# A change to a kernel

A Trainium2 kernel in raw Bass. Each change is traced through the code before it is run; then its result is given, and at the end why.

## The inputs

From the reference program:

~~~python
D_MODEL = 1024
BATCH = 1
SEQ = 256
DEPTH = 2
MEM_LEN = 256
EPS = 1e-6
N_EVEN = (DEPTH + 1) // 2
N_ODD = DEPTH // 2
MLSTM_HEADS = 4
MLSTM_DQK = 64
MLSTM_DV = 128
MLSTM_CHUNK = 64
GATE_SOFTCAP = 15.0
SB_HEADS = 4
SB_DH = 128
SB_BLOCK = 128
GDN_HEADS = 8
GDN_DK = 128
GDN_DV = 128
GDN_CONV = 4
GDN_CHUNK = 64
XA_HEADS = 4
XA_DH = D_MODEL // XA_HEADS
D_FF = 4 * D_MODEL
ML_QK = MLSTM_HEADS * MLSTM_DQK
ML_V = MLSTM_HEADS * MLSTM_DV
SB_W = SB_HEADS * SB_DH
AB_SIZES = (ML_QK, ML_QK, ML_V, ML_V, MLSTM_HEADS, MLSTM_HEADS, SB_W, SB_W, SB_W)
AB_IN = sum(AB_SIZES)
AB_OUT = ML_V + SB_W
GDN_QK = GDN_HEADS * GDN_DK
GDN_VW = GDN_HEADS * GDN_DV
GDN_CONV_CH = 2 * GDN_QK + GDN_VW
C_SIZES = (GDN_CONV_CH, GDN_VW, GDN_HEADS, GDN_HEADS)
C_IN = sum(C_SIZES)
HEAD_DIM = 64
ROPE_DIM = HEAD_DIM // 4
ROPE_THETA = 500000.0
N_FOX_HEADS = 8
N_DSA_HEADS = 8
N_MOBA_HEADS = D_MODEL // HEAD_DIM
DSA_KV_RANK = 128
DSA_NOPE_DIM = HEAD_DIM - ROPE_DIM
DSA_V_DIM = HEAD_DIM
def setup_inputs(seed=0):
    out = dict(first_inputs(seed))
    for name, value in second_inputs(seed + 1).items():
        if name != "x":
            out[name + "_2"] = value
    return out
def setup_inputs(seed=0):
    import zlib
    import numpy as np
    out = dict(_drawn_inputs(seed))
    spreads = {}
    factors = {'ab_b_i': 8.0,
     'ab_head_gain': 5.139,
     'c_head_gain': 6.787,
     'xa_norm': 8.0,
     'mem_norm': 8.0,
     'attn_norm_2': 5.035,
     'ffn_norm_2': 4.976,
     'final_norm_2': 2.839,
     'g_ckv_2': 8.0,
     'conv_b_2': 8.0}
    for name, (base, spread) in spreads.items():
        noise = np.random.default_rng([zlib.crc32(name.encode()), seed]).standard_normal(out[name].shape)
        drawn = base * np.exp(spread * noise) if base else spread * noise
        out[name] = jnp.asarray(drawn.astype(out[name].dtype))
    for name, factor in factors.items():
        out[name] = (out[name] * factor).astype(out[name].dtype)
    return out
~~~

## The kernel

This version passes the check below. Parts that the changes do not touch are left out, as marked.

~~~python
from contextlib import ExitStack
import numpy as np
import concourse.bass as bass
from concourse import mybir
F32 = mybir.dt.float32
F32R = mybir.dt.float32r
I32 = mybir.dt.int32
ACT = mybir.ActivationFunctionType
ALU = mybir.AluOpType
AX = mybir.AxisListType.X
P = 128
T = 256
TT = T // P
D = 1024
C = D // P
EPS = 1e-6
BIG = 1e30
# ... lines 18 to 22 left out
BANKS = 4
ML_H, SB_H, GD_H, XA_H, FOX_H, DSA_H, IDX_H, MOBA_H = 4, 4, 8, 4, 8, 8, 4, 16
# ... lines 25 to 50 left out
CONSTS = {}
def _const_columns():
    at = 0
    for name, n in (("inv_freq", 1), ("eps", 1), ("zero", 1), ("ones", T), ("ident", P),
# ... lines 55 to 57 left out
        CONSTS[name] = (at, n)
        at += n
    return at
N_CONST = _const_columns()
SMALLS = {}
def _small_columns():
    at = 0
    for name, n in (("mix_norm", 2 * C), ("xa_norm", 2 * C), ("mem_norm", C), ("mlp_norm", 2 * C), ("final_norm", C),
# ... lines 66 to 72 stand in the diff
N_SMALL = _small_columns()
class Counts:
    def __init__(self, eng, sems):
        self.eng, self.sems, self.seen = eng, sems, {}
    def expect(self, name, n=1):
        self.seen[name] = self.seen.get(name, 0) + n
        return self.seen[name]
    def more(self, name, n=1):
        self.eng.wait_ge(self.sems(name), self.expect(name, n))
def build_program(nc, panels, consts_in, smalls_in, x_in, mem_in, pos_in, out):
    with ExitStack() as ctx:
        def sb(name, shape, dt=F32):
            return ctx.enter_context(nc.sbuf_tensor(name, shape, dt))
        sems = {}
        def sem(name):
            if name not in sems:
                sems[name] = ctx.enter_context(nc.semaphore(name))
            return sems[name]
# ... lines 91 to 103 left out
        scratch, mix_hi = sb_over("scratch", "mix_hi", [P, C, T], F32, F32R)
        mixT, mix_lo = sb_over("mixT", "mix_lo", [P, C, T], F32, F32R)
        WORK = 17208
        work, work_r = sb_over("work", "work_parts", [P, WORK], F32, F32R)
# ... lines 108 to 111 left out
        ps_act = ctx.enter_context(nc.psum_tensor("ps_act", [P, BANKS, 2 * T], F32))
        ps_dve = ctx.enter_context(nc.psum_tensor("ps_dve", [P, BANKS, 2 * T], F32))
        panel_here = [sem(f"panel_here{i}") for i in range(RING)]
        def const(name, rows=P):
            at, n = CONSTS[name]
            return consts[0:rows, at:at + n]
        def small(name, rows=P):
            at, n = SMALLS[name]
            return smalls[0:rows, at:at + n]
# ... lines 121 to 123 left out
        def area(at, *shape, of=None):
            n = int(np.prod(shape))
            assert at + n <= WORK, (at, shape)
            v = (of or work)[:, at:at + n]
            if len(shape) == 2:
                return v.rearrange("p (a b) -> p a b", b=shape[1])
            if len(shape) == 3:
                return v.rearrange("p (a b c) -> p a b c", b=shape[1], c=shape[2])
# ... lines 132 to 137 stand in the diff
        scores_sb = [area(SM + 512 * i, 2, T) for i in range(3)]
        probs_sb = [area(SM + 1536 + 512 * i, 2, T) for i in range(3)]
        probs_t = [area(SM + 3072 + 512 * i, 512) for i in range(2)]
        negmax = [area(SM + 4096 + 8 * i, 8) for i in range(3)]
# ... lines 142 to 162 left out
        gd_row = lambda i: mixT[0:GD_H, (4 + i) % C, :]
        qk_sq = [area(13312 + 512 * i, 2, T) for i in range(2)]
        conv_y = [sq[:, 2 * i:2 * i + 2, :] for i in range(4)]
        gd_gb = [scratch[:, 2 * i:2 * i + 2, :] for i in range(2)]
        gd_dec = [scratch[:, 4 + i, :].rearrange("p (c s) -> p c s", c=2) for i in range(2)]
        gd_eg = [scratch[:, 6, i * P:(i + 1) * P] for i in range(2)]
# ... lines 169 to 179 stand in the diff
        idx_r = [area(12032 + 512 * i, 2, T) for i in range(2)]
# ... lines 181 to 188 stand in the diff
        ff_gu = [area(11264 + 512 * i, 2, T) for i in range(4)]
        ff_y = [area(13312 + 256 * i, T) for i in range(4)]
        ff_s = [area(14336 + 256 * i, T) for i in range(4)]
        sel = const("sel", 8).rearrange("p (h c) -> p h c", h=8)
# ... lines 193 to 196 left out
        def _(sp):
# ... lines 198 to 210 left out
                    sp.wait_ge(sem("panels_used"), r * RING + (s + 1 - RING))
                    sp.dma_start(ring[:, s, :], panels[r * RING + s]).then_inc(panel_here[s], 16)
            for n in range(rounds * RING, N_PANELS):
                sp.wait_ge(sem("panels_used"), n + 1 - RING)
# ... lines 215 to 219 left out
        def _(pool):
            def low_part(s, n):
                pool.wait_ge(sem("hi_made"), n + 1)
                pool.tensor_tensor(ring_lo[:, s, :], ring[:, s, :], plain(ring_hi[:, s, :]),
                                   ALU.subtract).then_inc(sem("lo_made"), 1)
# ... lines 225 to 231 left out
        def _(pe):
            told = Counts(pe, sem)
            state = {"head": 0, "block": 0, "used": 0, "act": 0, "dve": 0}
            owner = {"act": [], "dve": []}
            def bank(who, freed_by):
                n = state[who]
                state[who] += 1
                if n >= BANKS:
                    name, value = owner[who][n - BANKS]
                    pe.wait_ge(sem(name), value)
                owner[who].append((freed_by, told.expect(freed_by)))
                return (ps_act if who == "act" else ps_dve)[:, n % BANKS, :]
            def mm(o, lhsT, rhs, start, stop, full=None):
                ins = pe.matmul(o, lhsT, rhs, start=start, stop=stop, skip_group_check=True)
                mark(ins, full)
# ... lines 247 to 250 left out
                    ins.then_inc(sem("panels_used"), 1)
                    state["used"] -= 1
            def flip(o, a, full=None):
                mark(pe.transpose(o, a, ident[0:a.shape[0], 0:a.shape[0]]), full)
# ... lines 255 to 265 left out
            def project(who, freed_by, src, k_chunks, m_tiles, need=None, skip=(), then=None, after=None):
                for m0 in range(0, m_tiles, 2):
                    o = bank(who, freed_by)
                    for m in range(m0, m0 + 2):
                        for k in range(k_chunks):
                            if need and m == 0:
                                need(k)
                            s, cols, ends = weights()
                            if m in skip:
                                state["used"] += ends
                                continue
                            last = k == k_chunks - 1 and (m == m0 + 1 or m + 1 in skip)
                            product(o[:, (m - m0) * T:(m - m0 + 1) * T], (ring_hi[:, s, cols], ring_lo[:, s, cols]),
                                    (src[0][:, k, :], src[1][:, k, :]), k == 0, k == k_chunks - 1,
                                    who if last else None, ends)
                    if then and m0 == 0:
                        then()
                    if after:
                        after(m0 // 2)
# ... lines 285 to 311 left out
            def pairs_of(name):
                def need(k):
                    if k % 2 == 0:
# ... lines 315 to 321 stand in the diff
                        scores(s, bank("dve", "smax"))
                    if 2 <= s < heads + 2:
                        h = s - 2
# ... lines 325 to 350 stand in the diff
                project_tokens("act", "mem_values", x_parts, 2)
                norm_sums(added=4)
                project_tokens("act", "mem_values", x_parts, 2)
                project("act", "act_out", x_parts, C, 8, need=pairs_of("normed"))
                pe.wait_ge(sem("act_out"), told.seen["act_out"])
                def scores(h, o):
                    for t in range(TT):
                        for c in range(2):
# ... lines 359 to 367 stand in the diff
                        then=lambda: norm_sums(added=4))
                project("dve", "resid", (h_hi, h_lo), FF // P, C, need=pairs_of("hidden"))
            def ffn():
                project("dve", "gate_up", x_parts, C, 2 * FF2_C, need=pairs_of("stream_parts"),
                        then=lambda: norm_sums(added=4))
                project("dve", "resid", (f_hi, f_lo), FF2_C, C, need=lambda k: told.more("ff_hidden"))
            def rotate(raw, at, made="act_out"):
                pe.wait_ge(sem(made), at)
# ... lines 376 to 378 left out
            def gates_ab():
                o = bank("dve", "gate_sums")
                w_if = small("w_if").rearrange("p (k c) -> p k c", k=C)
# ... lines 382 to 424 left out
            pe.wait_ge(sem("act_out"), sb_at)
# ... lines 426 to 437 left out
            pe.wait_ge(sem("act_out"), told.seen["act_out"])
# ... lines 439 to 455 left out
            project("dve", "resid", mix_parts, C, 8,
                    need=lambda k: told.more("mix_parts", 3 if k == 0 else 1) if k in (0, 2) else None)
# ... lines 458 to 482 left out
            for half in range(2):
# ... lines 484 to 530 left out
                pe.wait_ge(sem("t_ready"), told.seen["t_ready"])
                at = {}
# ... lines 533 to 537 left out
                for hh in range(HALF):
                    pe.wait_ge(sem("act_out"), at[hh])
# ... lines 540 to 542 left out
                for hh in range(HALF):
                    pe.wait_ge(sem("act_out"), at[hh])
# ... lines 545 to 548 left out
                for hh in range(HALF):
                    h = half * HALF + hh
                    pe.wait_ge(sem("act_out"), at[hh])
# ... lines 552 to 555 left out
                for g in range(2):
                    pe.wait_ge(sem("osq"), told.seen["osq"] - 2 + 2 * g)
# ... lines 558 to 565 left out
            def gates_even():
                o = bank("dve", "gate_sums")
                w_fi = small("w_fi").rearrange("p (k c) -> p k c", k=C)
# ... lines 569 to 580 left out
            pe.wait_ge(sem("act_out"), ckv_at)
            mm(bank("act", "rstd")[:, 0:T], ones, sq[:, 0, :], True, True, "act")
            project("act", "act_out", x_parts, C, 4)
            dq_at = told.seen["act_out"]
            pe.wait_ge(sem("roped"), told.seen["roped"])
            for t in range(TT):
                for i in range(2):
                    o = bank("act", "idx_relu")
                    r = slice(64 * i, 64 * i + 64)
                    for g in range(2):
# ... lines 591 to 642 stand in the diff
            for n in range(8):
                rotate((mo_q if n < 4 else mo_k)[:, 2 * (n % 4):2 * (n % 4) + 2, :], n + 1, "moba_qk")
# ... lines 645 to 659 stand in the diff
        def _(act):
            told = Counts(act, sem)
            state = {"n": 0, "norm": 0, "split": 0}
            said, last = {}, []
            def tell(ins, name):
                said[name] = said.get(name, 0) + 1
                ins.then_inc(sem(name), 1)
                last[:] = [name]
            def settle():
                if last:
                    act.wait_ge(sem(last[0]), said[last[0]])
            def step(ins):
                tell(ins, "act_step")
                settle()
# ... lines 674 to 679 left out
            def take():
                n = state["n"]
                state["n"] += 1
                settle()
                act.wait_ge(sem("act_full"), n + 1)
                return ps_act[:, n % BANKS, :]
            def copy_out(dst, scale=1.0, name="act_out", cols=2 * T, func=ACT.Copy):
                src = take()[:, 0:cols]
                if len(dst.shape) == 3:
                    src = src.rearrange("p (a b) -> p a b", b=dst.shape[2])
                tell(act.activation(dst, src, func, scale=scale), name)
# ... lines 691 to 698 left out
            def rsqrt(cols, mean):
                log_exp()
                o = take()
                r = rstd[:, state["norm"] % 2, 0:cols]
                state["norm"] += 1
                m = meansq[:, (state["norm"] - 1) % 2, 0:cols]
# ... lines 705 to 727 stand in the diff
                step(act.activation(dst, dst, ACT.Exp, scale=-1.0))
                return act.activation(dst, dst, ACT.Ln, bias=1.0)
            def memory_keys(l, start, stop):
                for p in range(start, stop):
                    reach(f"xk{l}", 2 * p + 1)
                    copy_out(xk[:, 2 * p:2 * p + 2, :], name="mem_keys")
            def xa(l):
                for p in range(4):
                    reach(f"xv{l}", 2 * p + 1)
                    if p == 2:
                        rsqrt(T, 1.0 / D)
                    copy_out(xv[:, :, p * T:(p + 1) * T], name="mem_values")
                for p in range(4):
# ... lines 741 to 747 stand in the diff
                rsqrt(T, 1.0 / D)
                for m in range(0, FF // P, 2):
                    reach(f"w1_{l}", m + 1)
                    told.more("relu")
                    settle()
                    step(act.activation(hT[:, m:m + 2, :], hT[:, m:m + 2, :], ACT.Square))
                    tell(act.activation(h_hi[:, m:m + 2, :], hT[:, m:m + 2, :], ACT.Copy), "hidden_hi")
# ... lines 755 to 775 left out
            for p, (dst, scale) in enumerate(drains):
# ... lines 777 to 789 left out
            drains = [(ml_q, {}), (ml_k, {"scale": 64 ** -0.5})]
            drains += [(ml_v[:, :, p * T:(p + 1) * T], {}) for p in range(2)]
            drains += [(ml_gate[:, 2 * p:2 * p + 2, :], {}) for p in range(2)]
            for s in range(SB_H + 2):
# ... lines 794 to 806 left out
                if s <= SB_H:
                    reach("ab_in", 15 + 2 * s)
                    copy_out(drains[s + 1][0], **drains[s + 1][1])
# ... lines 810 to 813 left out
            for h in range(ML_H):
                told.more("ml_d")
                for j in range(2):
                    ins = act.activation(ml_w[h % 2][:, j, :], ml_d[h % 2][:, j, :], ACT.Exp,
                                         bias=ab_cols[:, 4 * j + h:4 * j + h + 1])
# ... lines 819 to 872 left out
            for half in range(2):
                for s in range(HALF + 1):
                    if s < HALF:
                        h = half * HALF + s
                        told.more("gb")
                        for c in range(2):
                            act.activation(gd_dec[h % 2][:, c, :], gd_dec[h % 2][:, c, :], ACT.Exp,
                                           bias=gd_cols[:, 4 + c, h:h + 1])
                        act.activation(gd_eg[h % 2], gd_gb[h % 2][:, 0, P:T], ACT.Exp)
                        settle()
                        tell(act.activation(gd_kc[h % 2], gd_cols[:, 0, h:h + 1], ACT.Exp, scale=-1.0,
                                       bias=gd_gb[h % 2][:, 0, P - 1:P]), "decays")
# ... lines 885 to 938 left out
            tell(act.activation(ev[:, EV_CKV, :], o[:, 0:T], ACT.Copy), "act_out")
            rsqrt(T, 1.0 / P)
            for p in range(2):
                reach("even_in", 2 * p + 7)
                copy_out(ev[:, EV_DQ + 2 * p:EV_DQ + 2 * p + 2, :], scale=0.125)
            reach("even_in", 10)
            for i in range(4):
# ... lines 946 to 952 stand in the diff
            for p in range(2):
                reach("even_in", 2 * p + 15)
# ... lines 955 to 969 stand in the diff
            rsqrt(T, 1.0 / D)
            told.more("norm_columns", TT)
            for p in range(4):
# ... lines 973 to 982 stand in the diff
        @block.vector
        def _(dve):
            told = Counts(dve, sem)
            state = {"n": 0, "norm": 0}
            said, last = {}, []
            def tell(ins, name):
                said[name] = said.get(name, 0) + 1
                ins.then_inc(sem(name), 1)
                last[:] = [name]
            def settle():
                if last:
                    dve.wait_ge(sem(last[0]), said[last[0]])
            def step(ins):
                tell(ins, "dve_step")
                settle()
            def take():
                n = state["n"]
                state["n"] += 1
                settle()
                dve.wait_ge(sem("dve_full"), n + 1)
                return ps_dve[:, n % BANKS, :]
# ... lines 1004 to 1012 left out
            def spread(ap, n):
                return ap.rearrange("p (a b) -> p a b", a=1).broadcast_to((ap.shape[0], n, ap.shape[1]))
# ... lines 1015 to 1049 left out
                    tell(dve.tensor_tensor(xT[:, c:c + 2, :], xT[:, c:c + 2, :], o, ALU.add), "resid")
# ... lines 1051 to 1062 left out
            def mix_parts(drained):
                for c in range(0, C, 2):
                    if drained[c // 2]:
                        told.more("mix_out", drained[c // 2])
                    in_parts(mix_hi, mix_lo, mixT, slice(c, c + 2), "mix_parts")
            def mix_half(p0):
                for c in (2 * p0, 2 * p0 + 2):
                    in_parts(mix_hi, mix_lo, mixT, slice(c, c + 2), "mix_parts")
# ... lines 1071 to 1084 stand in the diff
                    if s:
                        h = s - 1
# ... lines 1087 to 1094 stand in the diff
                o = pair(take())
                dve.tensor_tensor(rope_tmp, o, spread(sinT[:, :], 2), ALU.mult)
                step(dve.tensor_tensor(raw, raw, spread(cosT[:, :], 2), ALU.mult))
                tell(dve.tensor_tensor(raw, raw, rope_tmp, ALU.add), "roped")
            def causal_mask(name):
                return pair(const(name))
            xa_gain, mlp_gain, ffn_gain = small("xa_norm"), small("mlp_norm"), small("ffn_norm_2")
# ... lines 1102 to 1108 stand in the diff
                f = spread(factors(T), 2)
                for m in range(0, FF // P + 2, 2):
                    if m < FF // P:
                        o = pair(take())
                        tell(dve.scalar_tensor_tensor(hT[:, m:m + 2, :], o, 0.0, f, ALU.max, ALU.mult), "relu")
                    if m:
                        cs = slice(m - 2, m)
# ... lines 1116 to 1119 left out
            def ffn(l, gain, add):
                f = spread(factors(T), 2)
                w = small("conv_w_2").rearrange("p (l m j) -> p l m j", l=2, j=3)[:, l]
                bias = small("conv_b_2")[:, l * FF2_C:(l + 1) * FF2_C]
# ... lines 1124 to 1190 left out
            tell(dve.tensor_copy(ab_cols[:, 0:8], take()[:, 0:8]), "cols")
# ... lines 1192 to 1272 left out
            tell(dve.tensor_scalar(gd_cols[:, 4:6, :], gd_cols[:, 0:2, :], -1.0, None, ALU.mult), "cols")
# ... lines 1274 to 1334 left out
            renorm(xT, small("final_norm"), "renewed")
            norm(small("attn_norm_2")[:, 0:C])
            r = lambda i: ev_rows[0:FOX_H, i, :]
            o = take()
            dve.tensor_copy(iw, o[:, T:T + 8].rearrange("p (a b) -> p a b", b=4))
            tell(dve.tensor_scalar(r(1), o[0:FOX_H, 0:T], small("b_fox_f_2", FOX_H), None, ALU.add), "gate_sums")
# ... lines 1341 to 1347 stand in the diff
            tell(dve.scalar_tensor_tensor(ckv_n, ev[:, EV_CKV, :], small("g_ckv_2"), f, ALU.mult, ALU.mult), "ckv")
            causal = causal_mask("causal")
            for i in range(4):
# ... lines 1351 to 1362 left out
            step(dve.scalar_tensor_tensor(idx_acc, idx_acc, 0.0625, causal, ALU.mult, ALU.add))
            for _ in range(TOPK // 8):
                for t in range(TT):
                    ins = dve.max(top8[:, t, :], idx_acc[:, t, :])
                step(ins)
                for t in range(TT):
                    ins = dve.match_replace(idx_acc[:, t, :], top8[:, t, :], idx_acc[:, t, :], -3e38)
# ... lines 1370 to 1380 stand in the diff
            for t in range(TT):
                ins = dve.tensor_tensor_reduce(mo_diag, f[:, t * P:(t + 1) * P], ident, 1.0, 0.0, ALU.mult,
                                               ALU.add, mo_norm[:, t:t + 1])
                tell(ins, "norm_columns")
                settle()
            for n in range(8):
                raw = (mo_q if n < 4 else mo_k)[:, 2 * (n % 4):2 * (n % 4) + 2, :]
                tell(dve.scalar_tensor_tensor(raw, pair(take()), 0.125 if n < 4 else 1.0, spread(f, 2), ALU.mult,
# ... lines 1389 to 1396 stand in the diff
def blocks_of(w):
    k, m = w.shape
    return w.reshape(k // P, P, m // P, P).transpose(2, 0, 1, 3).reshape(-1, P, P)
def columns(a):
    a = np.asarray(a)
    return a.reshape(-1, P).T
def feature_major(a):
    return np.ascontiguousarray(a.T.reshape(C, P, T).transpose(1, 0, 2))
def weight_stream(i):
    wi, e = i["ab_w_in"][0], i["w_in_even_2"][0]
    at = np.cumsum([0, 256, 256, 512, 512, 4, 4, 512, 512, 512])
    mq, mk, mv, mo, _, _, sq_, sk, sv = (wi[:, at[n]:at[n + 1]] for n in range(9))
    at = np.cumsum([0, 512, 512, 512, 8, 512, 128, 16, 256, 64, 4])
    fq, fk, fv, _, dq, ckv, kr, iq, ik, _ = (e[:, at[n]:at[n + 1]] for n in range(10))
# ... lines 1411 to 1424 left out
    parts = []
# ... lines 1426 to 1431 left out
def small_operands(i):
    s = np.zeros((P, N_SMALL), i["x"].dtype)
    def put(name, a):
        at, n = SMALLS[name]
        a = a.reshape(a.shape[0], -1)
        assert a.shape[1] == n, (name, a.shape)
        s[0:a.shape[0], at:at + n] = a
    for name in ("mix_norm", "xa_norm", "mem_norm", "mlp_norm", "final_norm", "attn_norm_2", "ffn_norm_2",
                 "final_norm_2", "ab_head_gain", "c_head_gain", "g_ckv_2", "conv_b_2"):
        put(name, columns(i[name]))
    put("c_conv_w", i["c_conv_w"][0].reshape(4, 24, P).transpose(2, 1, 0))
    put("conv_w_2", i["conv_w_2"].reshape(2, 3, FF2_C, P).transpose(3, 0, 2, 1))
    for name in ("ab_b_i", "ab_b_f", "c_a_log", "c_dt_bias", "b_fox_f_2"):
        put(name, i[name][0][:, None])
    w, e = i["ab_w_in"][0], i["w_in_even_2"][0]
    narrow = {"w_if": w[:, 1536:1544], "w_ba": i["c_w_in"][0][:, 4096:4112],
# ... lines 1448 to 1456 stand in the diff
    c = np.zeros((P, N_CONST), np.float32)
    def put(name, a):
        at, n = CONSTS[name]
        c[0:a.shape[0], at:at + n] = a.reshape(a.shape[0], n)
    i = np.arange(P)
    t = np.arange(T)
    put("ident", np.eye(P))
# ... lines 1464 to 1475 left out
    put("strict_t", np.where(first < other, 0.0, -BIG))
    put("strict01_t", np.where(first < other, 1.0, 0.0))
    levels = np.zeros((P, LEVELS, P))
    for k in range(LEVELS):
        s, q = i[:, None] >> k, i[None, :] >> k
        levels[:, k, :] = (s % 2 == 0) & (q == s + 1)
    put("levels_t", levels)
# ... lines 1483 to 1489 stand in the diff
        freq[base:base + 8, 0] = inv
    put("inv_freq", freq)
    put("eps", np.full((P, 1), EPS))
# ... lines 1493 to 1510 left out
~~~

## The check

Each version is built for the chip and then run in the instruction-level simulator with its race detector on. The run must end, and the outputs must be finite and agree with the reference within bounds. A version can fail by a data race, a semaphore race, a deadlock, NaN or inf, wrong values, a read of memory that it has not written, or a refusal by the build. The simulator fills memory that was never written with NaN and refuses most reads of bytes that still belong to an earlier tile.

## Change 1, to the kernel above

~~~diff
--- before.py
+++ after.py
@@ -66,7 +66,7 @@
                     ("attn_norm_2", 2 * C), ("ffn_norm_2", 2 * C), ("final_norm_2", C), ("ab_head_gain", ML_H),
                     ("c_head_gain", 1), ("c_conv_w", 24 * 4), ("conv_w_2", 2 * FF2_C * 3), ("conv_b_2", 2 * FF2_C),
                     ("g_ckv_2", 1), ("ab_b_i", 1), ("ab_b_f", 1), ("c_a_log", 1), ("c_dt_bias", 1), ("b_fox_f_2", 1),
-                    ("w_if", C * 8), ("w_ba", C * 16), ("w_fi", C * 12), ("w_uk_2", 4 * P), ("w_uv_2", DSA_H * 64)):
+                    ("w_if", C * 8), ("w_ba", C * 16), ("w_fi", C * 12), ("w_uk_2", DSA_H * 64), ("w_uv_2", DSA_H * 64)):
         SMALLS[name] = (at, n)
         at += n
     return at
@@ -132,6 +132,8 @@
             return v
         def pair(ap):
             return ap.rearrange("p (a b) -> p a b", b=T)
+        def spread_rows(ap):
+            return ap.rearrange("p (a b) -> p a b", a=1).broadcast_to((ap.shape[0], 2, ap.shape[1]))
         def plain(ap):
             return ap.bitcast(F32)
         SM = WORK - 8 * 512 - 48
@@ -169,11 +171,11 @@
         gd_kc = [scratch[:, 7, i:i + 1] for i in range(2)]
         ev = area(0, 17, T)
         EV_IQ, EV_IK, EV_KR, EV_CKV, EV_DQ, EV_FQ, EV_FK = 0, 2, 3, 4, 5, 9, 13
-        fv = area(4352, 2, 512)
-        qlat = area(5376, 8, T)
-        olat = area(7424, 8, T)
+        fv, dv = (area(4352 + 1040 * i, 2 * 8, 65) for i in range(2))
+        dk = area(6432, 4, T)
+        sel_r = area(7456, 8 * P, of=work_r)
+        rows_r = area(8480, T, of=work_r)
         ckv_n = area(9472, T)
-        ckv_tok = area(9728, 2, P)
         ev_rows = area(9984, 4, T)
         dsa_mask = area(11008, 2, T)
         idx_acc = area(11520, 2, T)
@@ -181,8 +183,15 @@
         iw = area(13056, 2, 4)
         top8 = area(13064, 2, 8)
         rope_tmp = sq[:, 2:4, :]
-        mo_q, mo_k, mo_v = area(0, 8, T), area(2048, 8, T), area(4096, 2, D)
-        mo_diag, mo_norm = area(6144, P), area(6144 + P, TT)
+        mo_q, mo_k, mo_v = area(0, 8, T), area(2048, 8, T), area(4096, 2 * 16, 65)
+        mo_diag, mo_norm = area(6176, P), area(6176 + P, TT)
+        AT = WORK - 3 * 1024 - 2 * 768 - 2 * T - 48
+        pair_scores = [area(AT + 1024 * i, 4, T) for i in range(3)]
+        pair_pt = [area(AT + 3072 + 768 * i, 2, 384) for i in range(2)]
+        pair_out = [area(AT + 4608 + T * i, T) for i in range(2)]
+        pair_max = [area(AT + 5120 + 8 * i, 8) for i in range(3)]
+        pair_rcp = [area(AT + 5144 + 8 * i, 8) for i in range(2)]
+        head_cols = {}
         xq, xk, xv = area(0, 8, T), area(2048, 8, T), area(4096, TT, D)
         h_hi, h_lo, hT = area(0, 32, T, of=work_r), area(8192, 32, T, of=work_r), area(8192, 32, T)
         f_hi, f_lo, ffT = area(0, FF2_C, T, of=work_r), area(5632, FF2_C, T, of=work_r), area(5632, FF2_C, T)
@@ -315,7 +324,7 @@
                         told.more(name)
                 return need
             x_parts, mix_parts = (x_hi, x_lo), (mix_hi, mix_lo)
-            def softmax_heads(heads, scores, values, causal=True, drained="mix_out"):
+            def softmax_heads(heads, scores, values):
                 at = {}
                 for s in range(heads + 3):
                     if s < heads:
@@ -325,26 +334,66 @@
                         o = bank("act", "act_out")
                         at[h] = told.seen["act_out"]
                         told.more("pnorm")
-                        blocks = [(0, 0, 0), (0, 1, P), (1, 1, T)] if causal else \
-                            [(k, t, k * T + t * P) for k in range(2) for t in range(2)]
+                        blocks = [(k, t, k * T + t * P) for k in range(2) for t in range(2)]
                         for n, (k, t, to) in enumerate(blocks):
                             flip(o[:, to:to + P], probs_sb[h % 3][:, t, k * P:(k + 1) * P],
                                  "act" if n == len(blocks) - 1 else None)
                     if s >= 3:
                         h = s - 3
                         pe.wait_ge(sem("act_out"), at[h])
-                        o = bank("act", drained)
+                        o = bank("act", "mix_out")
                         parts = values(h)
                         p = probs_t[h % 2]
-                        for n, (rows, to, v) in enumerate(parts):
+                        for n, (to, v) in enumerate(parts):
                             last = "act" if n == len(parts) - 1 else None
-                            mm(o[rows, to:to + T], v(0), p[:, 0:T], True, False)
-                            if causal:
-                                mm(o[rows, to + P:to + T], v(1), p[:, T:T + P], False, True, last)
-                            else:
-                                mm(o[rows, to:to + T], v(1), p[:, T:2 * T], False, True, last)
+                            mm(o[:, to:to + T], v(0), p[:, 0:T], True, False)
+                            mm(o[:, to:to + T], v(1), p[:, T:2 * T], False, True, last)
             def out_project():
                 project("dve", "resid", mix_parts, C, 8, need=pairs_of("mix_parts"))
+            def attend(name, pairs, keys, values, bias=None):
+                at = {}
+                feats = told.seen.get("mix_lo", 0)
+                for s in range(pairs + 4):
+                    if s < pairs:
+                        o = [bank("dve", "smax") for _ in range(2)]
+                        if bias:
+                            for i in range(2):
+                                bias(2 * s + i, o[i])
+                        for t in range(TT):
+                            n = (t + 1) * P
+                            for i in range(2):
+                                q, k = keys(s, slice(64 * i, 64 * i + 64))
+                                mm(o[i][:, t * T:t * T + n], q[:, t * P:(t + 1) * P], k[:, 0:n], not bias, True,
+                                   "dve" if t else None)
+                    if 2 <= s < pairs + 2:
+                        told.more("sexp")
+                        for i in range(2):
+                            o = bank("act", "act_out")
+                            for n, (k, t) in enumerate(((0, 0), (0, 1), (1, 1))):
+                                flip(o[:, n * P:(n + 1) * P], pair_scores[(s - 2) % 3][:, 2 * i + t, k * P:(k + 1) * P],
+                                     "act" if n == 2 else None)
+                        at[s - 2] = told.seen["act_out"]
+                    if 3 <= s < pairs + 3:
+                        p = s - 3
+                        pe.wait_ge(sem("act_out"), at[p])
+                        o = bank("dve", "head_scaled")
+                        for i in range(2):
+                            v, pt = values(2 * p + i), pair_pt[p % 2][:, i, :]
+                            a = o[:, i * 65:i * 65 + 65]
+                            mm(a, pt[:, 0:P], v[0], True, True)
+                            a = o[:, (2 + i) * 65:(2 + i) * 65 + 65]
+                            mm(a, pt[:, P:T], v[0], True, False)
+                            mm(a, pt[:, T:T + P], v[1], False, True, "dve" if i else None)
+                    if s >= 4:
+                        p = s - 4
+                        pe.wait_ge(sem("head_scaled"), told.seen["head_scaled"] - min(1, pairs + 3 - s))
+                        head_cols[name, p] = state["act"] % BANKS
+                        o = bank("act", "mix_lo")
+                        for t in range(TT):
+                            flip(o[:, t * P:(t + 1) * P], pair_out[p % 2][:, t * P:(t + 1) * P], "act" if t else None)
+                return feats
+            def out_project_chunks(feats):
+                project("dve", "resid", mix_parts, C, 8, need=lambda k: pe.wait_ge(sem("mix_lo"), feats + k + 1))
             def memory_keys(after=None):
                 project("act", "mem_keys", x_parts, C, 8, need=pairs_of("mem_parts"), after=after)
             def xa():
@@ -359,9 +408,9 @@
                             mm(o[:, t * T:(t + 1) * T], xq[:, 2 * h + c, t * P:(t + 1) * P], xk[:, 2 * h + c, :],
                                c == 0, c == 1, "dve" if t and c else None)
                 def values(h):
-                    return [(slice(0, P), c * T, lambda k, c=c: xv[:, k, h * T + c * P:h * T + (c + 1) * P])
+                    return [(c * T, lambda k, c=c: xv[:, k, h * T + c * P:h * T + (c + 1) * P])
                             for c in range(2)]
-                softmax_heads(XA_H, scores, values, causal=False)
+                softmax_heads(XA_H, scores, values)
                 out_project()
             def mlp():
                 project("dve", "relu", x_parts, C, FF // P, need=pairs_of("stream_parts"),
@@ -591,52 +640,33 @@
                         mm(o[:, g * T:(g + 1) * T], ev[r, EV_IQ + g, t * P:(t + 1) * P], ev[r, EV_IK, :], True,
                            True, "act" if g else None)
             told.more("ckv")
-            o = bank("act", "act_out")
-            for t in range(TT):
-                flip(o[:, t * P:(t + 1) * P], ckv_n[:, t * P:(t + 1) * P], "act" if t else None)
+            w_uk, w_uv = small("w_uk_2"), small("w_uv_2")
+            for g0 in range(0, 4, 2):
+                o = bank("dve", "dsa_keys")
+                for j in range(2):
+                    mm(o[:, j * T:(j + 1) * T], w_uk[:, (g0 + j) * P:(g0 + j + 1) * P], ckv_n, True, True,
+                       "dve" if j else None)
+            for k in range(2):
+                mm(bank("act", "act_out"), ckv_n[:, k * P:(k + 1) * P], w_uv, True, True, "act")
             project("act", "act_out", x_parts, C, 8)
             project_tokens("act", "act_out", x_parts, 2)
             rotate(ev[:, EV_DQ:EV_DQ + 2, :], dq_at)
             rotate(ev[:, EV_DQ + 2:EV_DQ + 4, :], dq_at)
             pe.wait_ge(sem("act_out"), told.seen["act_out"])
             told.more("gate_rows")
-            def half_rows(h):
-                return slice(64 * (h % 2), 64 * (h % 2) + 64)
-            def fox_scores(h, o):
-                r = half_rows(h)
-                for t in range(TT):
-                    n = (t + 1) * P
-                    mm(o[:, t * T:t * T + n], ev[r, EV_FQ + h // 2, t * P:(t + 1) * P],
-                       ev[r, EV_FK + h // 2, 0:n], True, False)
-                    mm(o[:, t * T:t * T + n], sel[0:FOX_H, h, :], ev_rows[0:FOX_H, 0, 0:n], False, True,
-                       "dve" if t else None)
-            softmax_heads(FOX_H, fox_scores, lambda h: [(half_rows(h), 0, lambda k: fv[:, k, h * 64:(h + 1) * 64])])
+            def fox_bias(h, o):
+                mm(o, sel_r[0:40, h * P:(h + 1) * P], spread_rows(rows_r[0:40, :]), True, False)
+            told.more("values_ones", 2)
+            told.more("sel_ready")
+            feats = attend("fox", FOX_H // 2,
+                           lambda p, r: (ev[r, EV_FQ + p, :], ev[r, EV_FK + p, :]),
+                           lambda h: [fv[:, k * 8 + h, :] for k in range(2)], bias=fox_bias)
             pe.wait_ge(sem("roped"), told.seen["roped"])
-            w_uk = small("w_uk_2").rearrange("p (g c) -> p g c", c=P)
-            w_uv = small("w_uv_2").rearrange("p (g c) -> p g c", c=64)
-            for i in range(2):
-                for g0 in range(0, 4, 2):
-                    o = bank("act", "act_out")
-                    r = half_rows(i)
-                    for j in range(2):
-                        mm(o[:, j * T:(j + 1) * T], w_uk[r, g0 + j, :], ev[r, EV_DQ + g0 + j, :], True, True,
-                           "act" if j else None)
-            pe.wait_ge(sem("act_out"), told.seen["act_out"])
-            def dsa_scores(h, o):
-                r = half_rows(h)
-                for t in range(TT):
-                    n = (t + 1) * P
-                    mm(o[:, t * T:t * T + n], qlat[:, h, t * P:(t + 1) * P], ckv_n[:, 0:n], True, False)
-                    mm(o[:, t * T:t * T + n], ev[r, EV_DQ + h // 2, t * P:(t + 1) * P], ev[r, EV_KR, 0:n],
-                       False, True, "dve" if t else None)
-            softmax_heads(DSA_H, dsa_scores, lambda h: [(slice(0, P), 0, lambda k: ckv_tok[:, k, :])], drained="act_out")
-            pe.wait_ge(sem("act_out"), told.seen["act_out"])
-            for g in range(4):
-                o = bank("act", "mix_out")
-                for i in range(2):
-                    mm(o[half_rows(i), 0:T], w_uv[:, 2 * g + i, :], olat[:, 2 * g + i, :], True, True,
-                       "act" if i else None)
-            out_project()
+            pe.wait_ge(sem("dsa_keys"), told.seen["dsa_keys"])
+            attend("dsa", DSA_H // 2,
+                   lambda p, r: (ev[r, EV_DQ + p, :], dk[r, p, :]),
+                   lambda h: [dv[:, k * 8 + h, :] for k in range(2)])
+            out_project_chunks(feats)
             ffn()
             project("dve", "moba_qk", x_parts, C, 16, need=pairs_of("stream_parts"),
                     then=lambda: norm_sums(added=4))
@@ -645,15 +675,11 @@
                 if n % 2:
                     project_tokens("act", "act_out", x_parts, 1)
             pe.wait_ge(sem("roped"), told.seen["roped"])
-            def moba_scores(h, o):
-                r = half_rows(h)
-                for t in range(TT):
-                    n = (t + 1) * P
-                    mm(o[:, t * T:t * T + n], mo_q[r, h // 2, t * P:(t + 1) * P], mo_k[r, h // 2, 0:n], True, True,
-                       "dve" if t else None)
-            softmax_heads(MOBA_H, moba_scores,
-                          lambda h: [(half_rows(h), 0, lambda k: mo_v[:, k, h * 64:(h + 1) * 64])])
-            out_project()
+            pe.wait_ge(sem("act_out"), told.seen["act_out"])
+            told.more("values_ones")
+            feats = attend("moba", MOBA_H // 2, lambda p, r: (mo_q[r, p, :], mo_k[r, p, :]),
+                           lambda h: [mo_v[:, k * 16 + h, :] for k in range(2)])
+            out_project_chunks(feats)
             ffn()
             norm_sums(added=3)
         @block.scalar
@@ -705,23 +731,35 @@
                 step(act.activation(m, o[:, 0:cols], ACT.Identity, bias=eps, scale=mean))
                 step(act.activation(r, m, ACT.Ln))
                 tell(act.activation(r, r, ACT.Exp, scale=-0.5), "rstd")
-            def softmax_heads(heads, causal, drain):
-                pt_cols = T + P if causal else 2 * T
+            def softmax_heads(heads, drain):
                 for s in range(heads + 3):
                     if s < heads:
                         told.more("smax")
                         for t in range(2):
-                            n = (t + 1) * P if causal else T
-                            ins = act.activation(probs_sb[s % 3][:, t, 0:n], scores_sb[s % 3][:, t, 0:n], ACT.Exp,
+                            ins = act.activation(probs_sb[s % 3][:, t, :], scores_sb[s % 3][:, t, :], ACT.Exp,
                                                  bias=negmax[s % 3][:, t:t + 1], accum_out=rowsum[s % 3][:, t:t + 1])
                         tell(ins, "sexp")
                     if 2 <= s < heads + 2:
-                        copy_out(probs_t[(s - 2) % 2][:, 0:pt_cols], cols=pt_cols)
+                        copy_out(probs_t[(s - 2) % 2], cols=2 * T)
                     if s >= 3:
                         drain(s - 3)
-            def head_out(h):
-                r = slice(64 * (h % 2), 64 * (h % 2) + 64)
-                tell(act.activation(mixT[r, h // 2, :], take()[r, 0:T], ACT.Copy), "mix_out")
+            def attend(pairs, chunk):
+                for s in range(pairs + 4):
+                    if s < pairs:
+                        told.more("pair_max")
+                        b = pair_scores[s % 3]
+                        for n in range(4):
+                            cols = P if n % 2 == 0 else T
+                            ins = act.activation(b[:, n, 0:cols], b[:, n, 0:cols], ACT.Exp,
+                                                 bias=pair_max[s % 3][:, 4 + n:5 + n])
+                        tell(ins, "sexp")
+                    if 2 <= s < pairs + 2:
+                        for i in range(2):
+                            copy_out(pair_pt[(s - 2) % 2][:, i, :], cols=T + P)
+                    if s >= 4:
+                        tell(act.activation(mix_hi[:, chunk + s - 4, :], take()[:, 0:T], ACT.Copy), "mix_hi")
+            def values_out(dst):
+                tell(act.activation(dst, take().rearrange("p (t h d) -> p t h d", t=2, d=64), ACT.Copy), "act_out")
             def logs(dst, src):
                 log_exp()
                 step(act.activation(dst, src, ACT.Abs))
@@ -741,7 +779,7 @@
                     reach(f"xq{l}", 2 * p + 1)
                     copy_out(xq[:, 2 * p:2 * p + 2, :], scale=(D // XA_H) ** -0.5)
                 reach(f"xo{l}")
-                softmax_heads(XA_H, False, lambda h: copy_out(mixT[:, 2 * h:2 * h + 2, :], name="mix_out"))
+                softmax_heads(XA_H, lambda h: copy_out(mixT[:, 2 * h:2 * h + 2, :], name="mix_out"))
                 squares(f"xo{l}", C, 4)
             def mlp(l):
                 reach(f"w1_{l}", 1)
@@ -946,7 +984,8 @@
                 if i >= 2:
                     told.more("idx_used")
                 copy_out(idx_r[i % 2], name="idx_relu", func=ACT.Relu)
-            copy_out(ckv_tok, cols=T)
+            for k in range(2):
+                copy_out(dv[:, 8 * k:8 * k + 8, 0:64])
             for p in range(2):
                 reach("even_in", 2 * p + 11)
                 copy_out(ev[:, EV_FQ + 2 * p:EV_FQ + 2 * p + 2, :], scale=0.125)
@@ -955,15 +994,11 @@
                 copy_out(ev[:, EV_FK + 2 * p:EV_FK + 2 * p + 2, :])
             for p in range(2):
                 reach("even_in", 2 * p + 19)
-                copy_out(fv[:, :, p * T:(p + 1) * T])
+                values_out(fv[:, :, 0:64].rearrange("p (t h) d -> p t h d", t=2)[:, :, 4 * p:4 * p + 4, :])
+            tell(act.activation(sel_r[0:40, :], const("sel", 40), ACT.Copy), "sel_ready")
             reach("even_out")
-            softmax_heads(FOX_H, True, head_out)
-            for i in range(2):
-                for g0 in range(0, 4, 2):
-                    copy_out(qlat[:, 2 * g0 + i:2 * g0 + i + 3:2, :])
-            softmax_heads(DSA_H, True, lambda h: copy_out(olat[:, h, :], cols=T))
-            for g in range(4):
-                copy_out(mixT[:, 4 + g, :], cols=T, name="mix_out")
+            attend(FOX_H // 2, 0)
+            attend(DSA_H // 2, 4)
             squares("even_out", C, 4)
             ffn(0)
             reach("odd_in", 1)
@@ -973,10 +1008,12 @@
                 reach("odd_in", 2 * p + 17)
                 o = pair(take())
                 for t in range(TT):
-                    ins = act.activation(mo_v[:, t, p * T:(p + 1) * T], o[:, t, :], ACT.Copy, scale=mo_norm[:, t:t + 1])
+                    ins = act.activation(mo_v[:, 16 * t + 4 * p:16 * t + 4 * p + 4, 0:64],
+                                         o[:, t, :].rearrange("p (h d) -> p h d", d=64), ACT.Copy,
+                                         scale=mo_norm[:, t:t + 1])
                 tell(ins, "act_out")
             reach("odd_out")
-            softmax_heads(MOBA_H, True, head_out)
+            attend(MOBA_H // 2, 0)
             squares("odd_out", C, 4)
             ffn(1)
             rsqrt(T, 1.0 / D)
@@ -1071,14 +1108,41 @@
             def mem_parts():
                 for c in range(0, C, 2):
                     in_parts(x_hi, x_lo, memn, slice(c, c + 2), "mem_parts")
-            def softmax_heads(heads, mask, causal=True):
+            def attend(name, pairs, mask, chunk):
+                for s in range(pairs + 5):
+                    if s < pairs:
+                        b, m = pair_scores[s % 3], pair_max[s % 3]
+                        for i in range(2):
+                            o = take()
+                            for t in range(2):
+                                n = (t + 1) * P
+                                ins = dve.tensor_tensor_reduce(b[:, 2 * i + t, 0:n], o[:, t * T:t * T + n],
+                                                               mask[:, t, 0:n], 1.0, -BIG, ALU.add, ALU.max,
+                                                               m[:, 2 * i + t:2 * i + t + 1])
+                            tell(ins, "smax")
+                        settle()
+                        tell(dve.tensor_scalar(m[:, 4:8], m[:, 0:4], -1.0, None, ALU.mult), "pair_max")
+                    if s >= 5:
+                        p = s - 5
+                        told.more("mix_hi")
+                        o = ps_act[:, head_cols[name, p], 0:T]
+                        tell(dve.tensor_tensor(mix_lo[:, chunk + p, :], o, plain(mix_hi[:, chunk + p, :]), ALU.subtract),
+                             "mix_lo")
+                    if 3 <= s < pairs + 3:
+                        p = s - 3
+                        o = take()[:, 0:260].rearrange("p (a b) -> p a b", b=65)
+                        f = pair_rcp[p % 2]
+                        step(dve.reciprocal(f[:, 0:4].rearrange("p (a b) -> p a b", b=1), o[:, :, 64:65]))
+                        tell(dve.tensor_tensor(pair_out[p % 2].rearrange("p (a b) -> p a b", b=64), o[:, :, 0:64],
+                                               f[:, 0:4].rearrange("p (a b) -> p a b", b=1).broadcast_to((P, 4, 64)),
+                                               ALU.mult), "head_scaled")
+            def softmax_heads(heads, mask):
                 for s in range(heads + 1):
                     if s < heads:
                         o = take()
                         b = scores_sb[s % 3]
                         for t in range(2):
-                            n = (t + 1) * P if causal else T
-                            ins = dve.tensor_tensor_reduce(b[:, t, 0:n], o[:, t * T:t * T + n], mask[:, t, 0:n], 1.0, -BIG,
+                            ins = dve.tensor_tensor_reduce(b[:, t, :], o[:, t * T:(t + 1) * T], mask[:, t, :], 1.0, -BIG,
                                                            ALU.add, ALU.max, rowsum_max[s % 3][:, t:t + 1])
                         step(ins)
                         tell(dve.tensor_scalar(negmax[s % 3][:, 0:2], rowsum_max[s % 3][:, 0:2], -1.0, None, ALU.mult), "smax")
@@ -1087,8 +1151,7 @@
                         told.more("sexp")
                         step(dve.reciprocal(rowsum[h % 3][:, 2:4], rowsum[h % 3][:, 0:2]))
                         for t in range(2):
-                            n = (t + 1) * P if causal else T
-                            ins = dve.tensor_scalar(probs_sb[h % 3][:, t, 0:n], probs_sb[h % 3][:, t, 0:n],
+                            ins = dve.tensor_scalar(probs_sb[h % 3][:, t, :], probs_sb[h % 3][:, t, :],
                                                     rowsum[h % 3][:, 2 + t:3 + t], None, ALU.mult)
                         tell(ins, "pnorm")
             def rope(raw):
@@ -1102,7 +1165,7 @@
             zero = const("zero")
             def xa(l):
                 norm(xa_gain[:, l * C:(l + 1) * C], ("mem_values", 4))
-                softmax_heads(XA_H, pair(zero.broadcast_to((P, TT * T))), causal=False)
+                softmax_heads(XA_H, pair(zero.broadcast_to((P, TT * T))))
                 mix_parts([1, 1, 1, 1])
                 residual(mlp_gain[:, l * C:(l + 1) * C], add=4)
             def mlp(l):
@@ -1341,7 +1404,12 @@
             told.more("gate_logs")
             step(log_sigmoid(r(1), r(2)))
             step(dve.tensor_tensor_scan(r(3), one, r(2), 0.0, ALU.mult, ALU.add))
-            tell(dve.tensor_scalar(r(0), r(3), -1.0, None, ALU.mult), "gate_rows")
+            step(dve.tensor_scalar(r(0), r(3), -1.0, None, ALU.mult))
+            step(dve.memset(plain(rows_r[0:40, :]), 0.0))
+            step(dve.tensor_copy(rows_r[0:8, :], r(0)))
+            tell(dve.tensor_tensor(rows_r[32:40, :], r(0), plain(rows_r[0:8, :]), ALU.subtract), "gate_rows")
+            for v in (fv, dv):
+                tell(dve.memset(v[:, :, 64:65], 1.0), "values_ones")
             rope(ev[:, 0:2, :])
             rope(ev[:, 2:4, :])
             f = factors(T)
@@ -1370,11 +1438,13 @@
                 step(ins)
             step(dve.tensor_scalar(dsa_mask, idx_acc, -2e38, -BIG, ALU.is_gt, ALU.mult))
             step(dve.tensor_tensor(dsa_mask, dsa_mask, causal, ALU.add))
+            for g in range(2):
+                tell(dve.tensor_tensor(dk[:, 2 * g:2 * g + 2, :], pair(take()), spread(ev[:, EV_KR, :], 2), ALU.add),
+                     "dsa_keys")
             rope(ev[:, EV_DQ:EV_DQ + 2, :])
             rope(ev[:, EV_DQ + 2:EV_DQ + 4, :])
-            softmax_heads(FOX_H, causal)
-            softmax_heads(DSA_H, dsa_mask)
-            mix_parts([4, 4, 2, 2])
+            attend("fox", FOX_H // 2, causal, 0)
+            attend("dsa", DSA_H // 2, dsa_mask, 4)
             residual(ffn_gain[:, 0:C], add=4)
             ffn(0, small("attn_norm_2")[:, C:2 * C], 4)
             f = factors(T)
@@ -1389,8 +1459,8 @@
                                               ALU.mult), "moba_qk")
             for n in range(8):
                 rope((mo_q if n < 4 else mo_k)[:, 2 * (n % 4):2 * (n % 4) + 2, :])
-            softmax_heads(MOBA_H, causal)
-            mix_parts([4, 4, 4, 4])
+            tell(dve.memset(mo_v[:, :, 64:65], 1.0), "values_ones")
+            attend("moba", MOBA_H // 2, causal, 0)
             residual(ffn_gain[:, C:2 * C], add=4)
             ffn(1, None, 3)
             renorm(xT, small("final_norm_2"), "renewed")
@@ -1448,9 +1518,9 @@
               "w_fi": np.concatenate([e[:, 1536:1544], e[:, 2520:2524]], axis=1)}
     for name, a in narrow.items():
         put(name, a.reshape(C, P, -1).transpose(1, 0, 2))
-    uk = np.zeros((2, 64, 4, P), s.dtype)
-    uk[:, 16:] = i["w_uk_2"][0].reshape(P, 4, 2, 48).transpose(2, 3, 1, 0)
-    put("w_uk_2", uk.reshape(P, 4 * P))
+    uk = np.zeros((P, DSA_H, 64), s.dtype)
+    uk[:, :, 16:] = i["w_uk_2"][0]
+    put("w_uk_2", uk)
     put("w_uv_2", i["w_uv_2"][0])
     return s
 def constants():
@@ -1483,7 +1553,7 @@
     sel = np.zeros((8, 8, P))
     for h in range(8):
         sel[h, h] = 1.0
-    put("sel", sel)
+    put("sel", np.concatenate([sel, np.zeros((24, 8, P)), sel]))
     freq = np.zeros((P, 1), np.float32)
     inv = np.float32(500000.0) ** (-np.arange(0, 16, 2, dtype=np.float32) / np.float32(16))
     for base in (0, 8, 64, 72):
~~~

### Trace

1. Hunks in order.
 - Small operand `w_uk_2` is widened to `DSA_H * 64`, which is still 512 columns.
 - `spread_rows` is added.
 - The `work` map gains `dv`, `dk`, `sel_r`, `rows_r`, `pair_scores`, `pair_pt`, `pair_out`, `pair_max`, `pair_rcp`. `fv` and `mo_v` become 65 wide. `qlat`, `olat`, `ckv_tok` go.
 - PE: `softmax_heads` is non-causal only. New `attend` and `out_project_chunks` use semaphores `smax`, `sexp`, `act_out`, `head_scaled`, `mix_lo`. `xa` drops its causal arguments. The even block gains `dsa_keys`, `values_ones`, `sel_ready`. MoBA goes through `attend`.
 - ACT: `attend` uses `pair_max`, `sexp`, `act_out`, `mix_hi`. `values_out` and the `sel_r` copy are new.
 - DVE: `attend`, the gate rows in `rows_r`, the ones columns, the `dk` sums.
 - Host: `w_uk_2` layout, and `sel` with 40 rows.

2. Space. `AT` = 17208 - 3072 - 1536 - 512 - 48 = 12040. `pair_scores` covers 12040 to 15112, `pair_pt` to 16648, `pair_out` to 17160, `pair_max` to 17184, `pair_rcp` to 17200, under 17208. `fv` is 4352 to 5392, `dv` to 6432, `dk` to 7456, `sel_r` to 8480, `rows_r` to 8736, below `ckv_n` at 9472. `mo_v` ends at 6176, where `mo_diag` starts. `pair_scores[0]` covers `idx_r`, `iw` and `top8`, but DVE is their last reader and also the first writer of `pair_scores`, with steps between. No overlap is live.

3. Are the new operands legal? `rows_r[32:40]` starts at a quadrant, and both its inputs start at partition 0. `sel` is 8 + 24 + 8 = 40 rows, so `const("sel", 40)` is filled, with zeros in rows 8 to 31 meeting the memset zeros of `rows_r`. The bias matmul writes 512 columns with start, and the score matmuls then pass `not bias`, False, so they accumulate on set bits, as the Trainium skill's PSUM page describes. Without a bias, the second start clears bits but not the finished data of the first range. Whether the builder minds a [40, 2, 256] moving operand against a flat output is not shown.

4. DSA keys. `w_uk[:, g*P:(g+1)*P]` gives rows (head parity, 64), matching `dk[r, p, :]`. The nope columns start at 16 and the rope rows come from `EV_KR`. PE issues two `dsa_keys` banks before the two DQ rotations, and DVE takes two before the two ropes. The orders match. The input shape of `w_uk_2` is not printed.

5. Bank order in `attend`. PE on "dve": two `smax` banks per s, then one `head_scaled` from s = 3. DVE: two takes, the `mix_lo` read (no take), then one take from s = 3. On "act": two `act_out` banks from s = 2, then `mix_lo` from s = 4, and ACT follows the same order. The banks match.

6. Could the tail deadlock? With pairs = 4, at s = 4 PE waits for `head_scaled` seen 2 - 1 = 1; at s = 7 it waits for 4 - 0 = 4. DVE scales pair p at s = p + 3, before its wait for `mix_hi` of that pair at s = p + 5. `head_cols` is stored while PE is traced, before the vector block, and takes the index before `bank` advances it. `mix_lo` counts start from `feats`. No cycle appears.

7. Ones columns and selector. DVE tells `values_ones` twice, and PE asks for 2, later a third. ACT tells `sel_ready` once and PE waits once. `gate_rows` now rides on the last write of `rows_r`. These waits are covered.

8. Who orders the exponentials before the transposes? ACT writes in place, `act.activation(b[:, n, 0:cols], b[:, n, 0:cols], ACT.Exp`, and signals `tell(ins, "sexp")`. PE at 2 <= s < pairs + 2 runs `told.more("sexp")` and then flips `pair_scores[(s - 2) % 3]`.
 - `told.more` waits for the engine's own count: `self.seen.get(name, 0) + n`. PE builds its own `told = Counts(pe, sem)`, starting empty.
 - Before the change, PE's `softmax_heads` used `told.more("pnorm")`; only DVE ran `told.more("sexp")`. After the change PE's `softmax_heads` still uses `pnorm`.
 - ACT's `softmax_heads` tells `sexp` once per head. The kept `xa` calls it with `XA_H` = 4, and xa is indexed by l with a gain of 2*C columns, so two layers give 8 increments on the same semaphore before the fox block.

9. Values by hand. Fox: PE at s = 2 waits for `sexp` >= 1, at s = 5 for >= 4. The semaphore stands at 8 already. DSA waits for 5 to 8, also met. MoBA waits for 9 to 16; fox and DSA have by then brought it to 16. All sixteen waits are met before the exponentials they are meant to follow.

10. Does another wait close it? At fox s = 2 PE's score banks wait for the `smax` of s = 0. DVE signals that after writing the raw scores, before `pair_max`, and ACT starts the exponential only after `pair_max`. The flip's bank, `bank("act", "act_out")`, waits for an `act_out` four act banks back: the first two flips' owners are FK copies, before `reach("even_out")` and the first exponential. `told.more("values_ones", 2)` and `told.more("sel_ready")` are earlier too. Nothing orders the flip of `pair_scores[0]` after ACT's write. The engines are independent and meet only through semaphores, as the Trainium skill's architecture page states.

11. Could unseen PE lines have raised PE's `sexp` count to 8? PE's `softmax_heads` is visible save for short lines accounted for by the older listing, and it has none. Other left-out PE lines belong to other blocks; no printed PE bank or wait names `sexp` outside `attend`.

12. The same gap weakens what follows: `probs` reach the value matmul as raw scores if PE runs ahead, so values would be off as well. The race detector would speak first, at fox's first pair, on the accesses PE read against ACT write. The forecast is a data race on `pair_scores` in SBUF, unordered on every schedule, with a hidden PE count of `sexp` as the only way out.

Verdict before the run: it fails with a data race (chance of passing: 8 in 100).

### Result

The version failed with a data race.

~~~text
PsumBankConflict: PSUM bank conflict (core 0): PE WRITE(ps_dve) and the earlier PE WRITE(ps_dve) both use PSUM bank 4, partitions 0-31, and nothing orders them: the earlier instruction is PE instruction #7537 and engine PE is only synchronized with PE instructions through #7533. PSUM collision: two Tensor Engine matmuls from different row tiles (stationary operands at SBUF partitions 0 and 64, tiling mode 64x128) write the same PSUM bank quadrant (partitions 0-127 and 0-127) without ordering. The PE array runs different row tiles of one tiling mode concurrently; on trn2 this is NRT error 1004 (PSUM_COLLISION) at 4 or more fp32 columns per matmul and silently wrong sums at 1-2 columns.
Prior Instruction I-8583 :  PE Matmult out=[dt.float32@ps_dve_set:[[2048, 128], [1, 512]]] in=[dt.float32r@work_parts_set+8480:[[17208, 40], [0, 2], [1, 256]], dt.float32r@work_parts_set+7584:[[17208, 40], [1, 128]]] start_tensor_calc=True stop_tensor_calc=False tile_size=(64, 128) tile_position=(0, 0)  update:S[panels_used]++1
Current Instruction I-8585 :  PE Matmult out=[dt.float32@ps_dve_set:[[2048, 128], [1, 128]]] in=[dt.float32@work_set+1104640:[[17208, 64], [1, 128]], dt.float32@work_set+1103616:[[17208, 64], [1, 128]]] start_tensor_calc=False stop_tensor_calc=True tile_size=(64, 128) tile_position=(64, 0) 
~~~

## Trying a fix

PE's #7537 writes the bank of an earlier PE write with nothing between. Prior I-8583 is `fox_bias` for h=1: `sel_r` at 7456 + 128 = 7584, 40 rows, tile (64, 128) at (0, 0). Current I-8585 is that head's score: 1103616 - 64 * 17208 = 2304 (`EV_FQ`), 1104640 gives 3328 (`EV_FK`), rows 64 up, tile position (64, 0). One tiling mode, two row tiles, one bank: the change grew the bias from 8 rows to 40. A repair needs a bias outside the 64-row mode. Zero-padding to 128 rows gives the order the old `dsa_scores` passed with, 128 rows before 64. The other `attend` calls have no bias. Also mended is the separate fault of steps 8 to 10: `xa` leaves `sexp` at 8 against PE's 1, so `attend` gets its own semaphore.

~~~diff
--- before.py
+++ after.py
@@ -367,5 +367,5 @@
                                    "dve" if t else None)
                     if 2 <= s < pairs + 2:
-                        told.more("sexp")
+                        told.more("pair_exp")
                         for i in range(2):
                             o = bank("act", "act_out")
@@ -656,5 +656,5 @@
             told.more("gate_rows")
             def fox_bias(h, o):
-                mm(o, sel_r[0:40, h * P:(h + 1) * P], spread_rows(rows_r[0:40, :]), True, False)
+                mm(o, sel_r[:, h * P:(h + 1) * P], spread_rows(rows_r), True, False)
             told.more("values_ones", 2)
             told.more("sel_ready")
@@ -753,5 +753,5 @@
                             ins = act.activation(b[:, n, 0:cols], b[:, n, 0:cols], ACT.Exp,
                                                  bias=pair_max[s % 3][:, 4 + n:5 + n])
-                        tell(ins, "sexp")
+                        tell(ins, "pair_exp")
                     if 2 <= s < pairs + 2:
                         for i in range(2):
@@ -996,5 +996,5 @@
                 reach("even_in", 2 * p + 19)
                 values_out(fv[:, :, 0:64].rearrange("p (t h) d -> p t h d", t=2)[:, :, 4 * p:4 * p + 4, :])
-            tell(act.activation(sel_r[0:40, :], const("sel", 40), ACT.Copy), "sel_ready")
+            tell(act.activation(sel_r, const("sel"), ACT.Copy), "sel_ready")
             reach("even_out")
             attend(FOX_H // 2, 0)
@@ -1406,5 +1406,5 @@
             step(dve.tensor_tensor_scan(r(3), one, r(2), 0.0, ALU.mult, ALU.add))
             step(dve.tensor_scalar(r(0), r(3), -1.0, None, ALU.mult))
-            step(dve.memset(plain(rows_r[0:40, :]), 0.0))
+            step(dve.memset(plain(rows_r), 0.0))
             step(dve.tensor_copy(rows_r[0:8, :], r(0)))
             tell(dve.tensor_tensor(rows_r[32:40, :], r(0), plain(rows_r[0:8, :]), ALU.subtract), "gate_rows")
~~~

All 128 rows put the bias in the full-array mode, and each score bank then sees one 64-row tile only. Rows 40 to 127 are zero on both sides: the host array starts as zeros and the memset covers all of `rows_r`. No space is added. `pair_exp` rises once per pair on ACT and is awaited once per pair on PE, 16 in all. The first message may have hidden faults in the new `attend` handshakes or values; those printed recount correctly. Chance of passing: 66 in 100.

The patched version passed the check.

The run confirms that the five edits together pass, though not on a chip. The full-row bias cures the collision and keeps the split bias. Neither it nor `pair_exp` was tested alone. In the message, #7537 is "the earlier instruction", not the later, and I-8584 lies between. "A repair needs a bias outside the 64-row mode" is too strong: odd heads' bias rows at partition 64 would share the score's tile. "leaves `sexp` at 8" guesses at left-out `xa` calls.

## Why change 1 failed

The rule is in the message and on the Trainium skill's PSUM page: different row tiles of one tiling mode must not write one bank and quadrant unordered. Even heads use the row tile at partition 0 for both matmuls. The old fox code put an 8-row selector matmul beside the odd half in one bank; likely its smaller tile was another mode. By the page, the failing version would raise error 1004 on trn2, at four or more columns per matmul.

The trace in hindsight. The outcome was reached by a wrong cause. Step 3 decided it: it looked at the 40-row bias beside the scores and closed on accumulation bits, without the row tiles.

Step 12 is false: "The race detector would speak first, at fox's first pair, on the accesses PE read against ACT write". The report is PE against PE in PSUM, at s = 0, before the first flip at s = 2.

The `sexp` fault of steps 8 to 11 was shown by no run. ACT's count of 8 rests on left-out calls of `xa`, and PE's count of 0 on unseen PE lines. The printed code supports it: `told = Counts(pe, sem)` starts empty. The patched version tells and awaits `pair_exp` only in `attend`, so it lacks that fault whether or not the failing version had it.

Step 3's doubt over the broadcast operand is settled: it built and ran.

Step 2 has a slip that does not bear on the result. `pair_scores[0]` covers 12040 to 13064, so it does not hold `top8`, which starts at 13064 and lies in `pair_scores[1]`; `idx_r` starts 8 columns below it, at 12032.

To carry over. When two matmuls write one PSUM bank, in one accumulation or not, work out each matmul's row tile from its start partition and row count. Two different row tiles of one tiling mode that write one quadrant of that bank can collide when neither a wait nor an explicit drain orders them, even when one follows the other on PE.
